# A change to a kernel

A Trainium2 kernel in raw Bass. Each change is traced through the code before it is run; then its result is given, and at the end why.

## The inputs

From the reference program:

~~~python
D_MODEL = 1024
BATCH = 1
SEQ = 1024
DEPTH = 1
GDN_HEADS = 4
GDN_HEAD_DIM = 128
GDN_WIDTH = GDN_HEADS * GDN_HEAD_DIM
GDN_CONV = 4
GDN_CHUNK = 64
DIL_HEADS = 8
DIL_HEAD_DIM = 64
DIL_WIDTH = DIL_HEADS * DIL_HEAD_DIM
DIL_PATTERNS = ((128, 1), (512, 4), (2048, 16))
BAND_BLOCK = 128
MIX_WIDTH = GDN_WIDTH + DIL_WIDTH
IN_COLS = 3 * GDN_WIDTH + GDN_WIDTH + 2 * GDN_HEADS + 3 * DIL_WIDTH
D_FF = 2816
FFN_CONV = 3
EPS = 1e-6
D_MIX = D_MODEL
D_A = D_MIX // 2
D_B = D_MIX - D_A
CHUNK = 128
H_A = 4
HD_A = D_A // H_A
H_B = 4
HD_B = D_B // H_B
CONV_W = 31
D_FF_2 = 4 * D_MODEL
IN_COLS_2 = 2 * D_A + 2 * D_B
_drawn_inputs = setup_inputs
def setup_inputs(seed=0):
    out = dict(first_inputs(seed))
    for name, value in second_inputs(seed + 1).items():
        if name != "x":
            out[name + "_2"] = value
    return out
def setup_inputs(seed=0):
    import zlib
    import numpy as np
    out = dict(_drawn_inputs(seed))
    spreads = {}
    factors = {'norm1_w': 3.159,
     'gdn_norm_w': 5.619,
     'norm2_w': 3.696,
     'sgu_ln_g_2': 4.012,
     'sgu_ln_b_2': 8.0,
     'conv_b_2': 3.793,
     'conv_ln_g_2': 2.751,
     'conv_ln_b_2': 7.267}
    for name, (base, spread) in spreads.items():
        noise = np.random.default_rng([zlib.crc32(name.encode()), seed]).standard_normal(out[name].shape)
        drawn = base * np.exp(spread * noise) if base else spread * noise
        out[name] = __import__('jax').numpy.asarray(drawn.astype(out[name].dtype))
    for name, factor in factors.items():
        out[name] = (out[name] * factor).astype(out[name].dtype)
    return out
~~~

## The kernel

This version passes the check below. Parts that the changes do not touch are left out, as marked.

~~~python
from contextlib import ExitStack
import numpy as np
import concourse.bass as bass
from concourse import mybir
F32 = mybir.dt.float32
F32R = mybir.dt.float32r
ACT = mybir.ActivationFunctionType
ALU = mybir.AluOpType
AX_X = mybir.AxisListType.X
P = 128
D = 1024
S = 1024
KT = D // P
TT = S // P
HALF = 512
EPS = 1e-6
# ... lines 17 to 24 left out
U_QKVB, U_QKV, U_Z, U_OUT1 = 0, 12, 24, 28
# ... lines 26 to 28 left out
C_N1, C_N2, C_NF, C_M1, C_M2, C_MF, C_CONV, C_CB, C_LG, C_LB = 0, 8, 16, 24, 32, 40, 48, 96, 100, 104
C_GN, C_FF01, C_FF2, C_C31 = 108, 128, 256, 384
C_SG, C_SB = 109, 113
T_EQ, T_IK, T_BP, T_G, T_NGC, T_NGAM, T_GE, T_KE, T_N = 0, 4, 8, 12, 16, 20, 24, 28, 32
# ... lines 33 to 60 left out
        self.tile, self.bank, self.act = {}, {}, {}
        self.singles, self.groups, self.shared = [], [], []
        self.at, self.matmul_us, self.vector_us = U_OUT1, 0.0, 0.0
# ... lines 64 to 85 left out
    def prep(self, k):
        if k < U_DENSE:
            self.put("high" if k in self.kept else "prep", k)
# ... lines 89 to 125 left out
    def down(self, f, a, p, stats=None):
# ... lines 127 to 146 left out
    def square(self, r, k):
        return ([("acc", r, k - 2)] if k >= 3 else []) + [("sq", r, k)]
# ... lines 149 to 264 left out
class Mixers:
    TILES = (4, 7, 0, 3), (5, 6, 1, 2)
# ... lines 267 to 380 left out
    def place(self):
        engine = {name: e for e, names in self.ON.items() for name in names}
        after = {stage: [] for stage in self.needs}
# ... lines 384 to 395 left out
        turn = {name: 0 for name in families}
# ... lines 397 to 399 left out
        self.at = {}
# ... lines 401 to 432 left out
def program(nc, a, out):
    ctx = ExitStack()
    with ctx:
# ... lines 436 to 439 left out
        def sb(name, shape, dt=F32, where=ctx):
            return where.enter_context(nc.sbuf_tensor(name, shape, dt))
        def sem(name):
            return ctx.enter_context(nc.semaphore(name))
        PS = ctx.enter_context(nc.psum_tensor("PS", [P, 8, HALF], F32))
        def acc(s):
            return PS[:, 2 * s:2 * s + 2, :].rearrange("p a b -> p (a b)")
# ... lines 447 to 450 left out
        par = sb("par", [P, 512])
        ident = sb("ident", [P, P])
        triu = sb("triu", [P, P])
        ones = sb("ones", [P, P])
        small = sb("small", [P, 256])
        bahl, baw = sb("bahl", [P, 8, 16], F32R), sb("baw", [P, 8, 8])
        bah, bal = bahl[:, :, 0:8], bahl[:, :, 8:16]
        tab = sb("tab", [P, TT, T_N])
        raw = sb("raw", [P, 2, D])
        wh, wl = sb("wh", [P, 4, D], F32R), sb("wl", [P, 4, D], F32R)
        hh, hl = sb("hh", [P, KT, S], F32R), sb("hl", [P, KT, S], F32R)
# ... lines 462 to 478 left out
        with ExitStack() as z:
            xin = sb("xin", [P, TT, D], where=z)
            pack = sb("pack", [P, 4, P], where=z)
        with ExitStack() as z:
            st = sb("st", [P, 4, S], where=z)
            cacc = sb("cacc", [P, 2, S], where=z)
            sqb = sb("sqb", [P, S], where=z)
            tmpt = cacc[:, 0, 0:HALF].rearrange("p (a b) -> p a b", b=64)
        with ExitStack() as z:
# ... lines 488 to 494 stand in the diff
            tail = sb("tail", [P, 2 * FF1, 2], where=z)
            gc, uc = sb("gc", [P, HALF], where=z), sb("uc", [P, HALF], where=z)
            nacc, sq = sb("nacc", [P, HALF], where=z), sb("sq", [P, HALF], where=z)
# ... lines 498 to 501 left out
            sgwt, bias = sb("sgwt", [P, GH, P], where=z), sb("bias", [P, GH, P], where=z)
            sgb, cs = sb("sgb", [P, HALF], where=z), sb("cs", [P, HALF], where=z)
        def whs(slot):
# ... lines 505 to 512 stand in the diff
            return 1 if r in (N_B, F_B, F_B + 1, N_B2, O_B) else 0
        def sums(r):
            return vg[:, 0] if r in (N_A, N_A2) else nacc[:]
# ... lines 516 to 539 left out
        def out_tile(t):
            return (vg if t < 2 else vt)[:, 2 * (t % 2):2 * (t % 2) + 2, :].rearrange("p a n -> p (a n)")
        def sent_before(k):
# ... lines 543 to 550 stand in the diff
            o_sq o_v o_sd o_r on_ready ot_mm og_ready oh_ready ol_ready
            vt_mm vb_ready s_mm s_max s_neg s_exp rd_ready s_even p_mm p_evac pv_mm b_hi b_lo
            x_done u_evac f_one f_two f_silu a_f a_hi a_lo r_relu d_mm q_sq q_acc q_cols q_v q_sd q_diag q_spread q_R
# ... lines 554 to 557 left out
        w_loaded = [sem(f"w_loaded{i}") for i in range(2)]
# ... lines 559 to 562 left out
        tile_moved = [sem(f"tile_moved{i}") for i in range(4)]
# ... lines 564 to 566 left out
        w_in, w_out, w_up, w_down = a["w_in"][0], a["w_out"][0], a["w_up"][0], a["w_down"][0]
        w_in2, w_out2, w_ff1, w_ff2 = a["w_in_2"][0], a["w_out_2"][0], a["w_ff1_2"][0], a["w_ff2_2"][0]
        def cols(w, c):
            return w.rearrange("(k p) n -> p k n", p=P)[:, :, bass.ds(c, P)]
# ... lines 571 to 584 left out
        def _(sp):
            def load(k, src, m=0, i=0, down=False):
                if k >= 2:
# ... lines 588 to 600 stand in the diff
            sp.dma_start(pack[C_CONV:C_CONV + 48, 0],
                         a["conv_qkv_w"][0].rearrange("a (r p) -> (a r) p", p=P)).then_inc(s["pack_loaded"], 16)
            for name, lo in (("conv_b_2", C_CB), ("conv_ln_g_2", C_LG), ("conv_ln_b_2", C_LB),
                             ("sgu_ln_g_2", C_SG), ("sgu_ln_b_2", C_SB)):
                sp.dma_start(pack[lo:lo + 4, 0], a[name][0].rearrange("(r p) -> r p", p=P)).then_inc(s["pack_loaded"], 16)
            sp.dma_start(pack[C_GN:C_GN + 1, 0], a["gdn_norm_w"]).then_inc(s["pack_loaded"], 16)
            ff = a["ffn_conv_w"][0].rearrange("a (r p) -> (a r) p", p=P)
# ... lines 608 to 617 stand in the diff
                    load(U_QKV + u, cols(w_in, (4 * i + u) * P), 4, i)
            def chunk(c):
                if c >= 2:
                    sp.wait_ge(s["og_ready"], c - 1)
                sp.dma_start(ch[:, c % 2], qkvz_s[:, :, c * P:(c + 1) * P]).then_inc(ch_loaded[c % 2], 16)
            def pair(i):
                if i >= 2:
                    sp.wait_ge(s["s_mm"], 12 * (i - 1))
                sp.dma_start(qkvb[i % 2][:], qkvb_s.rearrange("p (m t) s -> p m t s", m=3)[:, :, i, :]).then_inc(pair_loaded[i % 2], 16)
            for n in range(2):
                load(U_Z + n, cols(w_in, 1536 + P * n))
            sp.wait_ge(s["x_spilled"], 16)
# ... lines 630 to 663 left out
            def load(k, src, down=False):
                if k - 2 in kept:
                    sp.wait_ge(s["w_hi"], k - 1)
                else:
                    sp.wait_ge(s["w_lo"], dense.split_before(k - 1))
                dst = raw[:, k % 2] if down else raw[:, k % 2].rearrange("p (k n) -> p k n", k=KT)
                sp.dma_start(dst, src).then_inc(w_loaded[k % 2], 16)
                back(k - 1)
# ... lines 672 to 677 left out
            for stage in dense.order:
# ... lines 679 to 696 left out
                elif stage[0] == "group" and stage[4] == 0:
                    k, p = unit_of[("down",) + stage[1:4]], stage[3]
                    for m in range(2):
                        load(k + m, rows(w_down if stage[1] == 1 else w_ff2, (2 * p + m) * P), down=True)
            back(U_DENSE - 1)
            for b in range(4):
# ... lines 703 to 717 stand in the diff
            for i in range(3):
                for u in range(4):
                    pool.wait_ge(s["st_written"], 13 + u + 4 * i)
                    pool.dma_start(qkvz_s[:, bass.ds(4 * i + u, 1), :], st[:, u:u + 1]).then_inc(st_free[u], 16)
            nc.gpsimd.memset(G["TTf"][:], 0.0).then_inc(s["consts_set"], 1)
            nc.gpsimd.memset(G["St"][:], 0.0).then_inc(s["s_ready"], 1)
            for n in range(4):
                pool.wait_ge(s["st_written"], U_Z + n + 1)
                pool.dma_start(qkvz_s[:, 12 + n], st[:, n]).then_inc(st_free[n], 16)
            for b in range(4):
                pool.wait_ge(st_free[b], 16 * 7)
            pool.wait_ge(s["x_spilled"], 16)
# ... lines 730 to 732 left out
            for stage in dense.order:
# ... lines 734 to 744 left out
                elif stage[0] == "fturn":
                    a_, t = stage[1:]
                    pool.wait_ge(s["fin_evac"], count("fin_evac", *stage))
                    at = a_ * HALF + t * P
                    pool.dma_start(out[0, at:at + P, :], out_tile(t)).then_inc(out_moved[t], 16)
        @block.scalar
        def _(act):
            A = nc.scalar.activation
            def prep(k, slot, m=0, i=0):
                act.wait_ge(w_loaded[k % 2], 16 * (k // 2 + 1) + 8 * m * i)
# ... lines 755 to 797 stand in the diff
                      scale=par[:, bass.ds(C_CONV + 36 + 4 * i + u, 1)]).then_inc(s["tap0"], 1)
                    act.wait_ge(s["conv"], 12 * i + 3 * u + 3)
                    act.wait_ge(st_free[u], 48 + 16 * i)
                    if i < 2:
                        A(st[:, u], cacc[:, u % 2], ACT.Silu).then_inc(s["silu"], 1)
                        act.wait_ge(s["silu"], 4 * i + u + 1)
                        if i or u:
                            act.wait_ge(s["col_mm"], 4 * i + u)
# ... lines 806 to 819 stand in the diff
                    A(tmpt[:, 1], tmpt[:, 0], ACT.Sqrt).then_inc(s["tab_act"], 1)
                    act.wait_ge(s["tab_dve"], 2)
# ... lines 822 to 830 stand in the diff
                if name == "gam":
                    act.wait_ge(s["d_ready"], c + 1)
                    if c:
                        act.wait_ge(s["qd_ready"], c)
                    A(G["gam"][:], heads(1), ACT.Exp).then_inc(s["gam_ready"], 1)
                elif name == "E":
                    act.wait_ge(s["d_ready"], c + 1)
                    A(G["E"][:], G["E"][:], ACT.Exp).then_inc(s["e_ready"], 1)
# ... lines 839 to 885 left out
                elif name == "exp":
# ... lines 887 to 889 left out
                    A(soft(j)[:, e, 0:n], soft(j)[:, e, 0:n], ACT.Exp, bias=ac[:, 1, 2 * j + e:2 * j + e + 1],
                      accum_out=ac[:, 2, 2 * j + e:2 * j + e + 1]).then_inc(s["s_exp"], 1)
# ... lines 892 to 897 left out
                elif name == "pt":
                    j, m, e = stage[2:]
                    lo, hi, _ = mixers.keys(c, j, m)
# ... lines 901 to 905 left out
                elif name == "bhi":
                    j = stage[2]
                    at = mixers.TILES[p][j] * P
# ... lines 909 to 911 left out
            def evacuate(stage, dst, col, free, done_before):
                name, a_, j = stage
                J = j if name == "gate" else FF1 + j
                bank = PS[:, bank_of[stage][0], :]
# ... lines 916 to 930 left out
            for stage in dense.order:
# ... lines 932 to 1006 left out
                elif name == "dev":
# ... lines 1008 to 1013 left out
                    A(cs[:], vt[:, t], ACT.Square, bias=small[:, 40 + t:41 + t],
                      accum_out=small[:, 48 + t:49 + t]).then_inc(s["v_ssq"], 1)
# ... lines 1016 to 1057 left out
                elif name == "fcols":
                    act.wait_ge(s["q_v"], count("q_v", *stage))
                    A(small[:, 136:140], small[:, 128:132], ACT.Sqrt).then_inc(s["q_sd"], 1)
        @block.vector
        def _(dve):
            V_ = nc.vector
            TTo, STT, TS = V_.tensor_tensor, V_.scalar_tensor_tensor, V_.tensor_scalar
            chain = [0]
            def done(ins):
                chain[0] += 1
                ins.then_inc(s["v_chain"], 1)
                dve.wait_ge(s["v_chain"], chain[0])
# ... lines 1070 to 1135 stand in the diff
                            dve.wait_ge(s["conv"], 12 * i + 3 * u + d - 1)
# ... lines 1137 to 1143 stand in the diff
            dve.wait_ge(s["rows_loaded"], 32)
            TS(tmpt[:, 0].rearrange("p (t c) -> p t c", c=8), PS[:, 7, 0:96].rearrange("p (t c) -> p t c", c=12)[:, :, 1:9],
               EPS, None, ALU.add).then_inc(s["tab_dve"], 1)
# ... lines 1147 to 1152 left out
            STT(tmpt[:, 4, 32:64], tmpt[:, 4, 0:32], -1.0, tmpt[:, 4, 0:32], ALU.mult, ALU.max).then_inc(s["tab_dve"], 1)
            dve.wait_ge(s["tab_act"], 4)
# ... lines 1155 to 1169 left out
            done(TS(w, tmpt[:, 4, 0:32], 0.0, None, ALU.max))
            done(STT(pl, pl, 2.0, w, ALU.mult, ALU.add))
            done(STT(tab[:, :, T_G:T_G + 4], pl.rearrange("p (t c) -> p t c", c=4), -1.0,
# ... lines 1173 to 1180 stand in the diff
            done(V_.tensor_copy(ge, PS[:, 5, 32:64].rearrange("p (t c) -> p t c", c=4)))
            TTo(ke, ge, ngc, ALU.add).then_inc(s["tab_dve"], 1)
            dve.wait_ge(s["tab_act"], 7)
# ... lines 1184 to 1189 stand in the diff
                    last = STT(out[:, h], in0[:, h], tab[:, c, col + h:col + h + 1], in1(h), op0, op1)
                return last
            for stage in mixers.order["dve"]:
                name, c = stage[:2]
                p, i = c % 2, c // 2
                if name == "D":
# ... lines 1196 to 1198 left out
                    by_head(G["E"], heads(1), T_NGC, c, lambda h: neg[:], ALU.add, ALU.add).then_inc(s["d_ready"], 1)
# ... lines 1200 to 1278 left out
                elif name == "ttr":
                    j, m, e = stage[2:]
                    lo, hi, n = mixers.keys(c, j, m)
# ... lines 1282 to 1305 left out
                elif name == "blo":
                    j = stage[2]
                    at = mixers.TILES[p][j] * P
# ... lines 1309 to 1317 left out
            for stage in dense.order:
                name, a_ = stage[0], (stage[1] if len(stage) > 1 else None)
                bank = bank_of[stage][0] if stage in bank_of else None
# ... lines 1321 to 1344 left out
                elif name == "two":
                    J = stage[2]
                    dst = gc if J < FF1 else uc
# ... lines 1348 to 1371 left out
                elif name == "ax":
# ... lines 1373 to 1376 left out
                    col = (C_N2 if r in (N_A, N_B) else C_M1 if r in (F_A + 1, F_B + 1) else C_M2) + k
# ... lines 1378 to 1467 left out
                elif name == "fturn":
# ... lines 1469 to 1473 left out
                    two = PS[:, final_bank(a_, t):final_bank(a_, t) + 2, :].rearrange("p a n -> p (a n)")
                    STT(out_tile(t), two, small[:, 144 + t:145 + t], cg[:].rearrange("p a n -> p (a n)")[:, 0:D],
                        ALU.mult, ALU.mult).then_inc(s["fin_evac"], 1)
# ... lines 1477 to 1490 stand in the diff
                            last = mm(acc(bank)[:, t * HALF:(t + 1) * HALF], w(slot)[:, cut],
                                      h[:, kk, t * HALF:(t + 1) * HALF], start=kk == order[0] and n == 0,
                                      stop=kk == order[-1] and n == 2)
                last.then_inc(s["w_used"], 1)
            def down(k, slot, b, count, xw, m=0, i=0):
                pe.wait_ge(s["w_lo"], k + 1 + m * i)
                pe.wait_ge(s["a_lo"], count)
                for t in range(KT):
                    pe.wait_ge(s["x_written"], xw + t - 1)
                    cut = slice(t * P, t * P + P)
                    for n, (w, h) in enumerate(((whs, fh), (whs, fl), (wls, fh))):
                        for q in range(2):
                            last = mm(acc(2 + t % 2)[:, q * HALF:(q + 1) * HALF], w(slot)[:, cut],
                                      h[:, b, q * HALF:(q + 1) * HALF], start=n == 0, stop=n == 2)
                    last.then_inc(s["d_mm" if t < KT - 1 else "w_used"], 1)
            def columns(src, dst, stop):
# ... lines 1507 to 1522 stand in the diff
                    free(t)
                    for kk in range(KT):
                        cut = slice(kk * P, kk * P + P)
                        for n, (w, h) in enumerate(((wh, hh), (wl, hh), (wh, hl))):
# ... lines 1527 to 1553 stand in the diff
                    unit(U_QKV + u, u, u % 2, 4, i)
                    if 0 < 4 * i + u <= 8:
                        pe.wait_ge(s["st_written"], 12 + 4 * i + u)
# ... lines 1557 to 1559 left out
                        last.then_inc(s["col_mm"], 1)
# ... lines 1561 to 1566 left out
            last.then_inc(s["ba_mm"], 1)
            for n in range(4):
                pe.wait_ge(s["st_written"], U_Z + n - 1)
                unit(U_Z + n, n, n % 2)
                if n == 0:
                    pe.wait_ge(s["ba_copied"], 1)
                    for t in range(TT):
                        last = tr(PS[:, 6, 16 * t:16 * t + 16], cacc[0:16, 1, t * P:(t + 1) * P], ident[0:16, 0:16])
                    last.then_inc(s["ba_mm"], 1)
                elif n == 2:
                    pe.wait_ge(s["tab_dve"], 3)
                    mm(PS[:, 5, 0:32], triu[:], tab[:, :, T_G:T_G + 4], start=True, stop=True)
                    mm(PS[:, 5, 32:64], ones[:], tab[:, :, T_G:T_G + 4], start=True, stop=True).then_inc(s["tab_mm"], 1)
            def four(bank, left, right):
                for h in range(GH):
                    last = mm(heads(bank)[:, h], left[:, h], right[:, h], start=True, stop=True)
# ... lines 1583 to 1595 left out
            for stage in mixers.order["pe"]:
                name, c = stage[:2]
                p, i = c % 2, c // 2
                q_, k_, v_ = ch[:, p, 0:4], ch[:, p, 4:8], ch[:, p, 8:12]
                if name == "gc":
# ... lines 1601 to 1607 stand in the diff
                elif name == "kk":
                    pe.wait_ge(s["gam_ready"], c + 1)
# ... lines 1610 to 1637 left out
                elif name == "join":
                    pe.wait_ge(s["lev_u"], 7 * c + 7)
                    for h in range(GH):
                        last = mm(corner[0:64, h], G["U"][64:128, h], G["TTT"][64:128, 1, h], start=True, stop=True)
                    last.then_inc(s["lev_w"], 1)
                elif name == "qk":
# ... lines 1644 to 1650 stand in the diff
                    pe.wait_ge(s["at_ready"], c + 1)
                    turn_tiles(2, k_).then_inc(s["kT_mm"], 1)
# ... lines 1653 to 1679 left out
                    turn_tiles(2, G["on"]).then_inc(s["ot_mm"], 1)
                elif name == "vt":
                    pe.wait_ge(pair_loaded[i % 2], 16 * (i // 2 + 1))
# ... lines 1683 to 1689 stand in the diff
                elif name == "sc":
                    j, m = stage[2:]
                    lo, hi, _ = mixers.keys(c, j, m)
                    at, k = mixers.TILES[p][j] * P, step(c, j, m)
# ... lines 1694 to 1697 left out
                    for e in range(2):
                        rows_ = slice(64 * e, 64 * e + 64)
# ... lines 1700 to 1702 left out
                elif name == "tr":
                    j, m = stage[2:]
                    lo, hi, _ = mixers.keys(c, j, m)
# ... lines 1706 to 1713 left out
                elif name == "pv":
                    j, m = stage[2:]
                    lo, hi, n = mixers.keys(c, j, m)
# ... lines 1717 to 1746 left out
            def half_unit(stage, a_):
                k, bank = unit_of[stage], PS[:, bank_of[stage][0], :]
# ... lines 1749 to 1758 left out
            def down_group(stage):
                fn, a_, p, t = stage[1:]
                k, bank = unit_of["down", fn, a_, p], PS[:, bank_of[stage][0], :]
# ... lines 1762 to 1844 left out
    at = np.arange(P)
    row, col = at[:, None] % 64, at[None, :64]
# ... lines 1847 to 1864 left out
~~~

## The check

Each version is built for the chip and then run in the instruction-level simulator with its race detector on. The run must end, and the outputs must be finite and agree with the reference within bounds. A version can fail by a data race, a semaphore race, a deadlock, NaN or inf, wrong values, a read of memory that it has not written, or a refusal by the build. The simulator fills memory that was never written with NaN and refuses most reads of bytes that still belong to an earlier tile.

## Change 1, to the kernel above

~~~diff
--- before.py
+++ after.py
@@ -488,7 +488,7 @@
             sb("before_sqt", [P, 11, S], where=z)
             sqt = sb("sqt", [P, 2, S], where=z)
             diag = sb("diag", [P, TT, P], where=z)
-            hf = sb("hf", [P, 2, S], where=z)
+            Rb = sb("Rb", [P, S], where=z)
         with ExitStack() as z:
             fh, fl = sb("fh", [P, 3, HALF], F32R, where=z), sb("fl", [P, 3, HALF], F32R, where=z)
             ubuf = sb("ubuf", [P, HALF + 2], where=z)
@@ -505,8 +505,6 @@
             return wh[:, slot]
         def wls(slot):
             return wl[:, slot]
-        def normed(k):
-            return (hf if k // 2 % 2 == 0 else sqt)[:, k % 2]
         def span(a):
             return slice(a * HALF, a * HALF + HALF)
         def half_of(r):
@@ -543,8 +541,8 @@
             return sum(1 for m in sent if m < k and m % 4 == k % 4)
         def final_bank(a, t):
             return 6 if a == 0 else (6, 0, 2, 4)[t]
-        names = """const_loaded rows_loaded pack_loaded par_mm par_ready consts_set xt_mm x_written x_spilled w_hi w_lo
-            w_used n_sq n_v n_sd n_diag n_R n_x n_hi n_lo n_lo_odd v_chain tap0 conv silu
+        names = """const_loaded rows_loaded pack_loaded n1_loaded par_mm par_ready consts_set xt_mm x_written x_spilled w_hi w_lo
+            w_used n_sq n_v n_sd n_diag n_R n_hi n_lo scaled x_one r_copied v_chain tap0 conv silu
             col_mm ba_loaded ba_hi ba_lo ba_mm ba_copied st_written phase_end tab_dve tab_act tab_mm tables_loaded
             gc_mm d_ready gam_ready e_ready kk_mm lt_ready i_ready lev_l lev_u lev_w lev_t tf_ready tx_ready
             z_loaded qk_mm at_ready kT_mm ke_ready vT_mm v_ready qd_ready ks_mm r_ready u_mm u_ready o_mm su_mm s_ready
@@ -588,13 +586,9 @@
                     sp.wait_ge(s["w_lo"], k - 1 + m * i)
                 dst = raw[:, k % 2] if down else raw[:, k % 2].rearrange("p (k n) -> p k n", k=KT)
                 sp.dma_start(dst, src).then_inc(w_loaded[k % 2], 16)
-            for i in range(4):
-                sp.dma_start(xin[:, 2 * i:2 * i + 2], a["x"][0].rearrange("(t p) d -> p t d", p=P)[:, 2 * i:2 * i + 2])\
-                    .then_inc(tile_moved[i], 16)
-            for dst, src in ((ident, a["c_ident"]), (triu, a["c_triu"])):
-                sp.dma_start(dst[:], src).then_inc(s["const_loaded"], 16)
-            n = 0
-            for name, lo in (("norm1_w", C_N1), ("norm2_w", C_N2), ("final_norm_w", C_NF), ("norm1_g_2", C_M1),
+            sp.dma_start(ident[:], a["c_ident"]).then_inc(s["const_loaded"], 16)
+            sp.dma_start(pack[C_N1:C_N1 + 8, 0], a["norm1_w"][0].rearrange("(r p) -> r p", p=P)).then_inc(s["n1_loaded"], 16)
+            for name, lo in (("norm2_w", C_N2), ("final_norm_w", C_NF), ("norm1_g_2", C_M1),
                              ("norm2_g_2", C_M2), ("final_g_2", C_MF)):
                 v = a[name] if len(a[name].shape) == 1 else a[name][0]
                 sp.dma_start(pack[lo:lo + 8, 0], v.rearrange("(r p) -> r p", p=P)).then_inc(s["pack_loaded"], 16)
@@ -608,10 +602,12 @@
             sp.dma_start(pack[0:88, 1], ff[0:88, :]).then_inc(s["pack_loaded"], 16)
             sp.dma_start(pack[0:44, 2], ff[88:132, :]).then_inc(s["pack_loaded"], 16)
             sp.dma_start(pack[0:124, 3], a["conv_w_2"][0].rearrange("a (r p) -> (a r) p", p=P)).then_inc(s["pack_loaded"], 16)
+            load(U_QKVB + 1, cols(w_in, 2056 + P))
+            sp.dma_start(triu[:], a["c_triu"]).then_inc(s["const_loaded"], 16)
             for dst, src in ((small[:, 0:4], a["dt_bias"][0]), (small[:, 4:8], a["a_log"][0])):
                 sp.dma_start(dst, src.partition_broadcast(P)).then_inc(s["rows_loaded"], 16)
             sp.dma_start(baw[:], w_in.rearrange("(k p) n -> p k n", p=P)[:, :, 2048:2056]).then_inc(s["ba_loaded"], 16)
-            for n in range(12):
+            for n in range(2, 12):
                 load(U_QKVB + n, cols(w_in, 2056 + P * n))
             for i in range(3):
                 for u in range(4):
@@ -703,15 +699,10 @@
                 sp.wait_ge(out_moved[b], 32)
         @block.gpsimd
         def _(pool):
-            def norm_halves(q):
-                for k in range(1, KT, 2):
-                    pool.wait_ge(s["n_hi"], KT * q + k + 1)
-                    nc.gpsimd.tensor_tensor(hl[:, k], normed(k), hh[:, k].bitcast(F32), ALU.subtract).then_inc(s["n_lo_odd"], 1)
             nc.gpsimd.memset(ones[:], 1.0).then_inc(s["consts_set"], 1)
-            pool.wait_ge(s["const_loaded"], 32)
-            pool.wait_ge(s["x_written"], KT)
+            pool.wait_ge(s["x_written"], 12)
+            pool.wait_ge(s["x_one"], 4)
             pool.dma_start(x_s, x[:]).then_inc(s["x_spilled"], 16)
-            norm_halves(0)
             for n in range(12):
                 pool.wait_ge(s["st_written"], n + 1)
                 pool.dma_start(qkvb_s[:, n], st[:, n % 4]).then_inc(st_free[n % 4], 16)
@@ -755,43 +746,71 @@
                 if k >= 4:
                     act.wait_ge(s["w_used"], k - 3 + m * i)
                 A(whs(slot), raw[:, k % 2], ACT.Copy).then_inc(s["w_hi"], 1)
-            def square(r, k, xbase):
-                act.wait_ge(s["x_written"], xbase + k + 1)
-                if k >= 3:
-                    act.wait_ge(s["n_acc"], 7 * (r - 1) + k - 2)
-                A(sqt[:, k % 2] if k else nacc[:], x[:, k], ACT.Square).then_inc(s["n_sq"], 1)
-            def norm_root(r):
-                act.wait_ge(s["n_v"], r + 1)
-                A(small[:, 16:24], small[:, 8:16], ACT.Sqrt).then_inc(s["n_sd"], 1)
-            def norm_stats(r, xbase):
-                for k in range(KT):
-                    square(r, k, xbase)
-                norm_root(r)
-            def norm_halves(q):
-                for k in range(KT):
-                    act.wait_ge(s["n_x"], KT * q + k + 1)
-                    A(hh[:, k], normed(k), ACT.Copy).then_inc(s["n_hi"], 1)
-            for t in range(TT):
+            def square(t):
                 act.wait_ge(tile_moved[t // 2], 16)
                 if t:
                     act.wait_ge(s["n_sq"], t)
-                A(acc(3), xin[:, t], ACT.Square, accum_out=small[:, 200 + t:201 + t]).then_inc(s["n_sq"], 1)
-            norm_root(0)
+                A(sqt[:, t % 2], xin[:, t], ACT.Square, accum_out=small[:, 200 + t:201 + t]).then_inc(s["n_sq"], 1)
+            def copied(j):
+                if 8 <= j < 12:
+                    act.wait_ge(s["x_one"], j - 7)
+                else:
+                    act.wait_ge(s["x_written"], j + 1 if j < 8 else j - 3)
+            def copy(k):
+                act.wait_ge(s["xt_mm"], KT + k + 1)
+                A(x[:, k, span(1)], PS[:, 4 + k % 4, :], ACT.Copy).then_inc(s["x_one"], 1)
+            def high(j):
+                copied(j)
+                k, half = j % KT, span(j // KT)
+                A(hh[:, k, half], x[:, k, half], ACT.Copy, scale=par[:, C_N1 + k:C_N1 + k + 1]).then_inc(s["n_hi"], 1)
+            def tokens_in(i):
+                act.dma_start(xin[:, 2 * i:2 * i + 2], a["x"][0].rearrange("(t p) d -> p t d", p=P)[:, 2 * i:2 * i + 2])\
+                    .then_inc(tile_moved[i], 16)
+            tokens_in(0)
+            tokens_in(1)
+            act.dma_start(raw[:, 0].rearrange("p (k n) -> p k n", k=KT), cols(w_in, 2056)).then_inc(w_loaded[0], 16)
+            tokens_in(2)
+            tokens_in(3)
+            square(0)
+            square(1)
+            square(2)
             prep(0, 0)
-            norm_halves(0)
+            act.wait_ge(s["par_ready"], 1)
+            for j in range(4):
+                high(j)
             prep(1, 1)
+            high(4)
+            high(5)
+            square(3)
+            high(6)
+            high(7)
+            square(4)
+            for k in range(4):
+                copy(k)
+                high(KT + k)
+                if k == 1:
+                    square(5)
+            square(6)
+            high(12)
+            high(13)
+            square(7)
+            high(14)
+            high(15)
+            act.wait_ge(s["n_v"], 1)
+            A(small[:, 16:24], small[:, 8:16], ACT.Sqrt).then_inc(s["n_sd"], 1)
             act.wait_ge(s["ba_loaded"], 16)
             A(bah, baw[:], ACT.Copy).then_inc(s["ba_hi"], 1)
             for n in range(12):
                 prep(n + 2, (n + 2) % 4)
-                act.wait_ge(s["w_used"], n + 1)
+                act.wait_ge(s["scaled"], n + 1)
                 if n >= 4:
                     act.wait_ge(st_free[n % 4], 16 * (n // 4))
-                A(st[:, n % 4], acc(n % 2), ACT.Copy, scale=(0.125 if n < 4 else 1.0)).then_inc(s["st_written"], 1)
+                A(st[:, n % 4], acc(n % 2 if n != 2 else 2), ACT.Copy, scale=(0.125 if n < 4 else 1.0)).then_inc(s["st_written"], 1)
+            act.wait_ge(s["par_ready"], 5)
             for i in range(3):
                 for u in range(4):
                     prep(U_QKV + u + 2, (u + 2) % 4, 4, i)
-                    act.wait_ge(s["w_used"], U_QKV + u + 1 + 4 * i)
+                    act.wait_ge(s["scaled"], U_QKV + u + 1 + 4 * i)
                     if i == 2 and u >= 2:
                         act.wait_ge(s["st_written"], 11 + 4 * i + u)
                     A(cacc[:, u % 2], acc(u % 2), ACT.Copy,
@@ -806,14 +825,18 @@
                         A(sqb[:], st[:, u], ACT.Square).then_inc(s["st_written"], 1)
                     else:
                         A(st[:, u], cacc[:, u % 2], ACT.Silu).then_inc(s["st_written"], 1)
-            act.wait_ge(s["ba_mm"], 1)
+            act.wait_ge(s["scaled"], U_Z + 1)
             act.wait_ge(s["st_written"], U_Z)
             A(cacc[0:16, 1, :], acc(2)[0:16], ACT.Copy).then_inc(s["ba_copied"], 1)
             for n in range(4):
                 prep(U_Z + n + 2, (n + 2) % 4)
-                act.wait_ge(s["w_used"], U_Z + n + 1)
+                if n == 3:
+                    act.wait_ge(s["tab_dve"], 4)
+                    for dst, src, sign in ((T_NGAM, T_NGC, -1.0), (T_GE, T_GE, 1.0), (T_KE, T_KE, 1.0)):
+                        A(tab[:, :, dst:dst + 4], tab[:, :, src:src + 4], ACT.Exp, scale=sign).then_inc(s["tab_act"], 1)
+                act.wait_ge(s["scaled"], U_Z + n + 2)
                 act.wait_ge(st_free[n], 96)
-                A(st[:, n], acc(n % 2), ACT.Silu).then_inc(s["st_written"], 1)
+                A(st[:, n], sqb[:], ACT.Silu).then_inc(s["st_written"], 1)
                 if n == 0:
                     act.wait_ge(s["rows_loaded"], 32)
                     act.wait_ge(s["tab_dve"], 1)
@@ -822,9 +845,6 @@
                     A(tmpt[:, 3, 0:32], tmpt[:, 2, 0:32], ACT.Sigmoid).then_inc(s["tab_act"], 1)
                     A(tmpt[:, 5, 0:32], tmpt[:, 4, 32:64], ACT.Exp, scale=-1.0).then_inc(s["tab_act"], 1)
                     A(small[:, 24:28], small[:, 4:8], ACT.Exp).then_inc(s["tab_act"], 1)
-            act.wait_ge(s["tab_dve"], 4)
-            for dst, src, sign in ((T_NGAM, T_NGC, -1.0), (T_GE, T_GE, 1.0), (T_KE, T_KE, 1.0)):
-                A(tab[:, :, dst:dst + 4], tab[:, :, src:src + 4], ACT.Exp, scale=sign).then_inc(s["tab_act"], 1)
             for stage in mixers.order["act"]:
                 name, c = stage[:2]
                 p, i = c % 2, c // 2
@@ -1070,66 +1090,67 @@
             def prep(k, slot, m=0, i=0):
                 dve.wait_ge(s["w_hi"], k + 1 + m * i)
                 TTo(wls(slot), raw[:, k % 2], whs(slot).bitcast(F32), ALU.subtract).then_inc(s["w_lo"], 1)
-            def add_square(r, k):
-                if k < 1:
-                    return
-                dve.wait_ge(s["n_sq"], KT * r + k + 1)
-                if k > 1:
-                    dve.wait_ge(s["n_acc"], 7 * (r - 1) + k - 1)
-                TTo(nacc[:], nacc[:], sqt[:, k % 2], ALU.add).then_inc(s["n_acc"], 1)
-            def norm_inverse(r):
-                if r:
-                    dve.wait_ge(s["n_cols"], r)
-                else:
-                    dve.wait_ge(s["n_sq"], TT)
-                TS(small[:, 8:16], PS[:, 5, 0:8] if r else small[:, 200:208], 1.0 / D, EPS, ALU.mult, ALU.add).then_inc(s["n_v"], 1)
-                dve.wait_ge(s["n_sd"], r + 1)
+            def copy(j):
+                dve.wait_ge(s["xt_mm"], j + 1)
+                V_.tensor_copy(x[:, j % KT, span(j // KT)], PS[:, 4 + j % 4, :]).then_inc(s["x_written"], 1)
+            def low(j):
+                k, half = j % KT, span(j // KT)
+                dve.wait_ge(s["n_hi"], j + 1)
+                STT(hl[:, k, half], x[:, k, half], par[:, C_N1 + k:C_N1 + k + 1], hh[:, k, half].bitcast(F32),
+                    ALU.mult, ALU.subtract).then_inc(s["n_lo"], 1)
+            def norm_mean():
+                dve.wait_ge(s["n_sq"], TT)
+                TS(small[:, 8:16], small[:, 200:208], 1.0 / D, EPS, ALU.mult, ALU.add).then_inc(s["n_v"], 1)
+            def norm_diagonal():
+                dve.wait_ge(s["n_sd"], 1)
                 done(V_.reciprocal(small[:, 24:32], small[:, 16:24]))
-            def norm_diagonal(r):
-                norm_inverse(r)
                 TTo(diag[:], again(ident[:], TT), first(small[:, 24:32], P), ALU.mult).then_inc(s["n_diag"], 1)
-            def norm_factor(r):
-                norm_diagonal(r)
-                dve.wait_ge(s["n_R"], r + 1)
-            def norm_halves(q, col):
-                for k in range(KT + 1):
-                    if k < KT:
-                        if k >= 4:
-                            dve.wait_ge(s["n_lo" if k % 2 == 0 else "n_lo_odd"], KT // 2 * q + k // 2 - 1)
-                        STT(normed(k), x[:, k], par[:, col + k:col + k + 1], acc(3), ALU.mult, ALU.mult).then_inc(s["n_x"], 1)
-                    if k % 2 == 1:
-                        dve.wait_ge(s["n_hi"], KT * q + k)
-                        TTo(hl[:, k - 1], normed(k - 1), hh[:, k - 1].bitcast(F32), ALU.subtract).then_inc(s["n_lo"], 1)
-            def norm_in_place(col, r=None):
-                for k in range(KT):
-                    STT(x[:, k], x[:, k], par[:, col + k:col + k + 1], acc(3), ALU.mult, ALU.mult).then_inc(s["x_written"], 1)
-                    if r is not None:
-                        add_square(r, k - 1)
-                if r is not None:
-                    add_square(r, KT - 1)
-            dve.wait_ge(s["const_loaded"], 32)
+            def by_token_scale(dst, src, k):
+                dve.wait_ge(s["w_used"], k)
+                TTo(dst, src, Rb[:], ALU.mult).then_inc(s["scaled"], 1)
             dve.wait_ge(s["par_mm"], 1)
-            V_.tensor_copy(par[:, 0:117], PS[:, 4, 0:117]).then_inc(s["par_ready"], 1)
-            V_.tensor_copy(par[:, 128:216], PS[:, 4, 128:216]).then_inc(s["par_ready"], 1)
-            V_.tensor_copy(par[:, 256:300], PS[:, 4, 256:300]).then_inc(s["par_ready"], 1)
-            V_.tensor_copy(par[:, 384:508], PS[:, 4, 384:508]).then_inc(s["par_ready"], 1)
-            for k in range(KT):
-                dve.wait_ge(s["xt_mm"], k + 1)
-                V_.tensor_copy(x[:, k], acc(k % 2)).then_inc(s["x_written"], 1)
-                if k == 3:
-                    norm_diagonal(0)
+            V_.tensor_copy(par[:, 0:8], PS[:, 0, 0:8]).then_inc(s["par_ready"], 1)
+            dve.wait_ge(s["par_ready"], 1)
+            for j in range(4):
+                copy(j)
             prep(0, 0)
+            for j in range(4, 8):
+                copy(j)
+            low(0)
+            prep(1, 1)
+            for j in range(1, 8):
+                low(j)
+            copy(12)
+            low(8)
+            copy(13)
+            low(9)
+            copy(14)
+            copy(15)
+            norm_mean()
+            low(10)
+            low(11)
+            norm_diagonal()
+            for j in range(12, 16):
+                low(j)
             dve.wait_ge(s["n_R"], 1)
-            dve.wait_ge(s["par_ready"], 4)
-            norm_halves(0, C_N1)
-            prep(1, 1)
+            V_.tensor_copy(Rb[:], acc(3)).then_inc(s["r_copied"], 1)
+            dve.wait_ge(s["r_copied"], 1)
             dve.wait_ge(s["ba_hi"], 1)
             TTo(bal, baw[:], bah.bitcast(F32), ALU.subtract).then_inc(s["ba_lo"], 1)
             for n in range(12):
                 prep(n + 2, (n + 2) % 4)
+                by_token_scale(acc(n % 2 if n != 2 else 2), acc(n % 2 if n != 2 else 2), n + 1)
+                if n == 4:
+                    dve.wait_ge(s["par_mm"], 2)
+                    V_.tensor_copy(par[:, 8:117], PS[:, 6, 8:117]).then_inc(s["par_ready"], 1)
+                    V_.tensor_copy(par[:, 128:216], PS[:, 6, 128:216]).then_inc(s["par_ready"], 1)
+                    V_.tensor_copy(par[:, 256:300], PS[:, 6, 256:300]).then_inc(s["par_ready"], 1)
+                    V_.tensor_copy(par[:, 384:508], PS[:, 6, 384:508]).then_inc(s["par_ready"], 1)
+                    dve.wait_ge(s["par_ready"], 5)
             for i in range(3):
                 for u in range(4):
                     prep(U_QKV + u + 2, (u + 2) % 4, 4, i)
+                    by_token_scale(acc(u % 2), acc(u % 2), U_QKV + 4 * i + u + 1)
                     dve.wait_ge(s["tap0"], 4 * i + u + 1)
                     for d in range(1, 4):
                         if d > 1:
@@ -1137,7 +1158,12 @@
                         STT(cacc[:, u % 2, d:S], acc(u % 2)[:, 0:S - d],
                             par[:, bass.ds(C_CONV + 12 * (3 - d) + 4 * i + u, 1)], cacc[:, u % 2, d:S],
                             ALU.mult, ALU.add).then_inc(s["conv"], 1)
+            dve.wait_ge(s["ba_mm"], 1)
+            TTo(acc(2)[0:16], acc(2)[0:16], Rb[0:16], ALU.mult).then_inc(s["scaled"], 1)
             prep(U_Z + 2, 2)
+            dve.wait_ge(s["st_written"], U_Z)
+            dve.wait_ge(s["col_mm"], 8)
+            by_token_scale(sqb[:], acc(0), U_Z + 1)
             dve.wait_ge(s["st_written"], U_Z)
             dve.wait_ge(s["col_mm"], 8)
             dve.wait_ge(s["ba_mm"], 2)
@@ -1173,8 +1199,11 @@
                      again(small[:, 24:28], TT), ALU.mult, ALU.mult))
             dve.sem_inc(s["tab_dve"], 1)
             prep(U_Z + 3, 3)
-            for n in range(2):
-                prep(U_OUT1 + n, n)
+            dve.wait_ge(s["st_written"], U_Z + 1)
+            by_token_scale(sqb[:], acc(1), U_Z + 2)
+            prep(U_OUT1, 0)
+            dve.wait_ge(s["st_written"], U_Z + 2)
+            by_token_scale(sqb[:], acc(0), U_Z + 3)
             dve.wait_ge(s["tab_mm"], 1)
             ge, ke, ngam, ngc = (tab[:, :, n:n + 4] for n in (T_GE, T_KE, T_NGAM, T_NGC))
             done(TS(ngc, PS[:, 5, 0:32].rearrange("p (t c) -> p t c", c=4), -1.0, None, ALU.mult))
@@ -1184,6 +1213,9 @@
             done(TS(ngam, ngam, -1.0, None, ALU.mult))
             done(TTo(ke, ke, tab[:, :, T_BP:T_BP + 4], ALU.mult))
             TTo(identc[:], ident[:, 0:64], ident[:, 64:128], ALU.add).then_inc(s["i_ready"], 1)
+            prep(U_OUT1 + 1, 1)
+            dve.wait_ge(s["st_written"], U_Z + 3)
+            by_token_scale(sqb[:], acc(1), U_Z + 4)
             dve.wait_ge(s["tables_loaded"], 48)
             def by_head(out, in0, col, c, in1, op0, op1):
                 for h in range(GH):
@@ -1477,14 +1509,12 @@
         @block.tensor
         def _(pe):
             mm, tr = nc.tensor.matmul, nc.tensor.transpose
-            def unit(k, slot, bank, m=0, i=0, stats=None, mixed_last=False):
+            def unit(k, slot, bank, m=0, i=0, mixed_last=False):
                 pe.wait_ge(s["w_lo"], k + 1 + m * i)
                 order = [4, 5, 6, 7, 0, 1, 2, 3] if mixed_last else list(range(KT))
                 for kk in order:
                     if mixed_last and kk == 0:
                         pe.wait_ge(s["m_lo"], TT)
-                    if stats is not None:
-                        pe.wait_ge(s["n_lo" if kk % 2 == 0 else "n_lo_odd"], KT // 2 * stats + kk // 2 + 1)
                     cut = slice(kk * P, kk * P + P)
                     for n, (w, h) in enumerate(((whs, hh), (whs, hl), (wls, hh))):
                         for t in range(2):
@@ -1507,16 +1537,6 @@
                 for t in range(TT):
                     last = mm(dst(t), src[:, t * P:(t + 1) * P], ones[:, 0:1], start=True, stop=True)
                 last.then_inc(*stop)
-            def norm_columns(r):
-                pe.wait_ge(s["n_acc"], 7 * r)
-                columns(nacc, lambda t: PS[:, 5, t:t + 1], (s["n_cols"], 1))
-            def norm_factor(r):
-                if r:
-                    norm_columns(r)
-                pe.wait_ge(s["n_diag"], r + 1)
-                for t in range(2):
-                    last = mm(acc(3)[:, t * HALF:(t + 1) * HALF], ones[:], diag[:, 4 * t:4 * t + 4, :], start=True, stop=True)
-                last.then_inc(s["n_R"], 1)
             def tokens(u, dst, free):
                 pe.wait_ge(s["w_lo"], u + 4)
                 for t in range(TT):
@@ -1527,27 +1547,76 @@
                             last = mm(dst(t), h[:, kk, t * P:(t + 1) * P], w[:, :, cut], start=kk == 0 and n == 0,
                                       stop=kk == KT - 1 and n == 2)
                     yield last, t
-            pe.wait_ge(s["const_loaded"], 32)
-            pe.wait_ge(s["pack_loaded"], 16 * 16)
-            for n, r in enumerate((117, 88, 44, 124)):
-                last = tr(PS[:, 4, n * P:n * P + r], pack[0:r, n], ident[0:r, 0:r])
-            last.then_inc(s["par_mm"], 1)
-            for i in range(4):
-                pe.wait_ge(tile_moved[i], 16)
-            for k in range(KT):
-                if k >= 2:
-                    pe.wait_ge(s["x_written"], k - 1)
-                for t in range(TT):
-                    last = tr(acc(k % 2)[:, t * P:(t + 1) * P], xin[:, t, k * P:(k + 1) * P], ident[:])
+            pe.wait_ge(s["const_loaded"], 16)
+            pe.wait_ge(s["n1_loaded"], 16)
+            tr(PS[:, 0, 0:8], pack[0:8, 0], ident[0:8, 0:8]).then_inc(s["par_mm"], 1)
+            def turn(j):
+                if 4 <= j < 12:
+                    pe.wait_ge(s["x_written"], j - 3)
+                elif j >= 12:
+                    pe.wait_ge(s["x_one"], j - 11)
+                for t in range(4):
+                    at = 4 * (j // KT) + t
+                    last = tr(PS[:, 4 + j % 4, t * P:(t + 1) * P], xin[:, at, j % KT * P:(j % KT + 1) * P], ident[:])
                 last.then_inc(s["xt_mm"], 1)
+            def product(n, w, h, j, start=False, stop=False):
+                k, half = j % KT, span(j // KT)
+                return mm(PS[:, 2 * n + j // KT, :], w[:, k * P:(k + 1) * P], h[:, k, half], start=start, stop=stop)
+            def with_high(n, j):
+                pe.wait_ge(s["n_hi"], j + 1)
+                product(n, whs(n), hh, j, start=j % KT == 0)
+            def with_low(n, j):
+                pe.wait_ge(s["n_lo"], j + 1)
+                product(n, wls(n), hh, j)
+                return product(n, whs(n), hl, j, stop=j % KT == KT - 1)
+            pe.wait_ge(tile_moved[0], 16)
+            pe.wait_ge(tile_moved[1], 16)
+            for j in range(4):
+                turn(j)
+            pe.wait_ge(s["par_ready"], 1)
+            pe.wait_ge(s["w_hi"], 1)
+            for j in range(KT):
+                with_high(0, j)
+                if j < 4:
+                    turn(4 + j)
+            pe.wait_ge(tile_moved[2], 16)
+            pe.wait_ge(tile_moved[3], 16)
+            for j in range(8, 12):
+                turn(j)
+            pe.wait_ge(s["w_hi"], 2)
+            for j in range(KT):
+                with_high(1, j)
+            pe.wait_ge(s["w_lo"], 2)
+            for j in range(KT):
+                with_low(0, j)
+                with_low(1, j)
+            for j in range(KT, 2 * KT):
+                with_high(0, j)
+                with_high(1, j)
+                if j < 12:
+                    turn(4 + j)
             pe.wait_ge(s["consts_set"], 1)
-            pe.wait_ge(s["x_written"], KT)
-            pe.wait_ge(s["par_ready"], 4)
-            norm_factor(0)
-            for n in range(12):
-                if n >= 2:
-                    pe.wait_ge(s["st_written"], n - 1)
-                unit(n, n % 4, n % 2, stats=0 if n == 0 else None)
+            pe.wait_ge(s["x_written"], 12)
+            for j in range(KT, 2 * KT):
+                if j == 13:
+                    pe.wait_ge(s["n_diag"], 1)
+                    for t in range(2):
+                        last = mm(acc(3)[:, t * HALF:(t + 1) * HALF], ones[:], diag[:, 4 * t:4 * t + 4, :], start=True, stop=True)
+                    last.then_inc(s["n_R"], 1)
+                for n in range(2):
+                    last = with_low(n, j)
+                    if j == 15:
+                        last.then_inc(s["w_used"], 1)
+            unit(2, 2, 2)
+            for n in range(3, 12):
+                pe.wait_ge(s["st_written"], n - 1)
+                unit(n, n % 4, n % 2)
+                if n == 4:
+                    pe.wait_ge(s["pack_loaded"], 16 * 15)
+                    pe.wait_ge(s["r_copied"], 1)
+                    for m, rows_ in enumerate((117, 88, 44, 124)):
+                        last = tr(PS[:, 6, m * P:m * P + rows_], pack[0:rows_, m], ident[0:rows_, 0:rows_])
+                    last.then_inc(s["par_mm"], 1)
             for i in range(3):
                 for u in range(4):
                     pe.wait_ge(s["st_written"], 11 + 4 * i + u)
@@ -1601,7 +1670,7 @@
                     if c:
                         pe.wait_ge(s["lev_t"], 6 * c)
                     else:
-                        pe.wait_ge(s["st_written"], U_OUT1)
+                        pe.wait_ge(s["scaled"], U_OUT1 + 1)
                     for h in range(GH):
                         last = mm(heads(1)[:, h], tab[:, c, T_G + h:T_G + h + 1].broadcast_to([P, P]), triu[:], start=True, stop=True)
                     last.then_inc(s["gc_mm"], 1)
@@ -1644,7 +1713,7 @@
                     if c:
                         pe.wait_ge(s["og_ready"], c)
                     else:
-                        pe.wait_ge(s["st_written"], U_OUT1)
+                        pe.wait_ge(s["scaled"], U_OUT1 + 1)
                     pe.wait_ge(ch_loaded[p], 16 * (i + 1))
                     four(2, k_, q_).then_inc(s["qk_mm"], 1)
                 elif name == "kT":
@@ -1683,7 +1752,7 @@
                     if c:
                         pe.wait_ge(s["s_max"], 12 * c)
                     else:
-                        pe.wait_ge(s["st_written"], U_OUT1)
+                        pe.wait_ge(s["scaled"], U_OUT1 + 1)
                     for t in range(TT):
                         last = tr(PS[:, 3 + t // 4, (t % 4) * P:(t % 4 + 1) * P], qkvb[i % 2][:, 2, t * P:(t + 1) * P], ident[:])
                     last.then_inc(s["vt_mm"], 1)
~~~

### Trace

1. Hunks in order.
- `hf` [P,2,S] becomes `Rb` [P,S]; `normed` goes.
- Names: `n1_loaded`, `scaled`, `x_one`, `r_copied` added; `n_x`, `n_lo_odd` dropped.
- SP: `ident` first, norm1_w under `n1_loaded`, other packs, `load(U_QKVB + 1)`, then `triu` on `const_loaded`; loads run from 2.
- Pool: no norm work; the x spill waits on `x_written` 12 and `x_one` 4.
- ACT: issues the x tiles and weight unit 0; squares, copies j=8..11, `high`; evacuations wait on `scaled`; table Exps move to n==3; z comes from `sqb`.
- DVE: copies, `low`, `Rb`, 29 token scalings, `par` in two parts.
- PE: half-tile transposes in banks 4..7, units 0 and 1 interleaved in banks 0..3, R in banks 6,7, unit 2 in banks 4,5; the first mixer stages wait on `scaled` 29.

2. Transpose banks. `turn(j)` writes bank 4+j%4. j=4 waits `x_written` 1, j=8 waits 5, j=11 waits 8, and j=12 waits `x_one` 1. DVE copies 0..7 and then 12..15; ACT copies 8..11. Each overwrite therefore follows the read of its own bank. R at j==13 waits `n_diag`, which DVE raises after `copy(15)`. Unit 2 in banks 4,5 comes after `x_written` 12. No bank conflict appears.

3. Does the early interleaving lock up? PE turns 0..3, then needs `w_hi` 1 and `n_hi` 1. ACT gives both after `par_ready` 1, which DVE raises from `par_mm` 1. Turns 4..7 free DVE copies 4..7; `high(4)` to `high(7)` need `x_written` 5..8. PE's `with_low` for j<8 needs DVE `low(0..7)` and `w_lo` 2, all before `copy(12)`. `turn(12)` then needs `x_one` 1, which `copy(0)` on ACT gives after `xt_mm` 9. `norm_mean` needs `n_sq` 8; ACT's `square(7)` follows `high(13)`, which needs `x_written` 10, and DVE has issued copies through 15. `n_sd` follows `high(15)`. This chain moves.

4. Units 0..11. `w_used` is raised twice at j==15, in unit order. DVE scales acc(0), acc(1), then acc(2) for n==2. ACT evacuates after `scaled` n+1. Unit 3 rewrites acc(1) after `st_written` 2, unit 4 acc(0) after 3. The parameter transposes use bank 6 after `r_copied` 1, and `pack` sits at 32 to 34 KiB of its region, past st, cacc and sqb (28 KiB). The pack count is 5+1+5+1+2+1 = 15, equal to the `16 * 15` waited for.

5. Is the scaling valid? R depends on the token only, so `(W * norm1) @ x` times `Rb` along columns gives the old product. q/k/v outputs are scaled before the taps: `by_token_scale` precedes `tap0`, which waits on `scaled`. The ba rows are multiplied by `Rb[0:16]`. One PSUM input and one SBUF input are legal on VectorE.

6. The z part. `scaled` is 12+12 = 24, ba 25, z 26..29. ACT n waits `U_Z + n + 2` = 26, 27, 28, 29. `sqb` is reused only after `st_written` 25, 26, 27, and first after `col_mm` 8. ACT n=3 splits `prep(29)`, waits `tab_dve` 4, then does the Exps. DVE reaches `tab_dve` 4 after scaling z2 and `tab_mm` 1, and only later does `prep(U_OUT1 + 1)` wait for `w_hi` 30. No cycle. PE unit 26 waits `st_written` 25, so acc(0) has been read. Mixer use of banks 1 to 4 waits on `scaled` 29, the last read of acc(1).

7. `Rb` lives from 56 to 60 KiB of its overlay until z3 is scaled, longer than `hf` did. Whether the mixer buffers overlap it is decided by allocations left out; nothing is concluded.

8. Weight semaphores. ACT's DMA raises `w_loaded[0]` for unit 0; SP's `load(2)` first waits for `w_lo` 1, which follows ACT's wait. Each x tile has its own `tile_moved[i]`. These are ordered.

9. `const_loaded`. Before, both DMAs raised it and PE and DVE waited for 32, the full total. Now `sp.dma_start(ident[:], a["c_ident"]).then_inc(s["const_loaded"], 16)` comes first, and `sp.dma_start(triu[:], a["c_triu"]).then_inc(s["const_loaded"], 16)` later. PE waits `pe.wait_ge(s["const_loaded"], 16)`. Does anything between the two hold SP until PE has passed? Only small pack DMAs and `load(U_QKVB + 1)` lie there; `load` waits only `if k >= 2`. SP therefore issues `triu` with no wait on `ident`'s completion or on PE. Both DMAs can be in flight on one semaphore, and increments from `triu` can help meet the wait for 16. The Trainium skill's DMA page says exactly this: two in-flight DMAs sharing a semaphore can pass a partial wait early, and issue order on SP is not completion order. `n1_loaded`, split off from `pack_loaded`, gives norm1_w the separation that `ident` lacks.

10. Does `n1_loaded` close it? It counts only norm1_w's load. The next consumer, `tr(PS[:, 0, 0:8], pack[0:8, 0], ident[0:8, 0:8])`, reads `ident` on the strength of the wait for 16. It stays open.

11. Who waits for `triu`? The removed waits for 32 on PE, DVE and Pool have no replacement. The first read is `mm(PS[:, 5, 0:32], triu[:], ...)` at z n==2, after `tab_dve` 3. Later weight loads on SP prove triu's load only on the SDMA engines that they share with it and once their full count is waited for, since completion is not FIFO per issuing engine. A left-out PE line could wait for 32, but the wait for 16 would still be ambiguous.

12. Weighing. Bank traffic, counts and the algebra hold. The weak point is `const_loaded`: a wait for 16 at PE's very start with two unordered increments of 16. It is met before the read of `triu`. The expected result is a report of a semaphore race; the version survives only if the detector treats SP's DMAs as completing in order.

Verdict before the run: it fails with a semaphore race (chance of passing: 22 in 100).

### Result

The version failed with a semaphore race.

~~~text
SemaphoreRace: SP (I-70) increments semaphore 100:const_loaded from 16 to 32 and is not ordered after PE (I-10691)'s wait for it >= 16, which can be met by SP (I-52) (incremented it to 16) and also by this update: on hardware the wait may pass after either.
~~~

## Trying a fix

Step 9 found this: I-52 is the `ident` DMA, I-70 `triu`'s, I-10691 PE's wait for 16. `triu` can move to another semaphore; PE's full-count `pack_loaded` wait at n == 4 then counts it, before its read.

~~~diff
--- before.py
+++ after.py
@@ -604,5 +604,5 @@
             sp.dma_start(pack[0:124, 3], a["conv_w_2"][0].rearrange("a (r p) -> (a r) p", p=P)).then_inc(s["pack_loaded"], 16)
             load(U_QKVB + 1, cols(w_in, 2056 + P))
-            sp.dma_start(triu[:], a["c_triu"]).then_inc(s["const_loaded"], 16)
+            sp.dma_start(triu[:], a["c_triu"]).then_inc(s["pack_loaded"], 16)
             for dst, src in ((small[:, 0:4], a["dt_bias"][0]), (small[:, 4:8], a["a_log"][0])):
                 sp.dma_start(dst, src.partition_broadcast(P)).then_inc(s["rows_loaded"], 16)
@@ -1613,5 +1613,5 @@
                 unit(n, n % 4, n % 2)
                 if n == 4:
-                    pe.wait_ge(s["pack_loaded"], 16 * 15)
+                    pe.wait_ge(s["pack_loaded"], 16 * 16)
                     pe.wait_ge(s["r_copied"], 1)
                     for m, rows_ in enumerate((117, 88, 44, 124)):
~~~

`const_loaded` keeps one increment, so its wait for 16 is exact. Fifteen packs and `triu` make 16 * 16, the full total, and PE passes that wait before z reads `triu`. SP issues `triu` without waiting on PE, so no cycle arises. A left-out wait on either semaphore could break, but none is likely. The larger risk is `Rb`, live through z at 56 to 60 KiB, where left-out mixer buffers may overlap it. Chance of passing: 77 in 100.

The patched version passed the check.

The run confirms that the race is gone; the version was not run on a chip. The patch cures the fault. PE's one wait for 16 * 16 covers the fifteen packs and `triu`, so the read of `triu` is ordered too. The parameter transposes at `n == 4` now also wait for `triu`, which they do not read. That no left-out wait uses either semaphore was a guess, and the pass agrees with it.

## Why change 1 failed

The rule decides: an increment that a wait does not count is safe if it is ordered after that wait, or after the increments that the wait counts. The load of `triu` was ordered after neither. The Trainium skill's DMA page gives the mechanism. Before the change, PE, DVE and Pool waited for 32, the full total, which no partial count could meet.

A chip could be harmed (not run). Completion is not FIFO per issuing engine, and two DMAs in flight on one semaphore can add up to 16 before `ident` has fully landed. PE could then transpose with `ident` bytes that have not landed.

The trace in hindsight. The forecast before the change's run was right, and steps 9 and 10 decided it. The counts hold: `pack_loaded` has 5+1+5+1+2+1 = 15 packs, and `scaled` reaches 12+12+1+4 = 29.

One detail in step 3 is false: ACT raises `w_hi` 1 in `prep(0, 0)`, before `act.wait_ge(s["par_ready"], 1)`, so only `n_hi` 1 comes after `par_ready` 1. The step's conclusion, that the chain moves, does not change.

Step 11's read of `triu` at z n==2 was not reported by the message. The patched version orders that read through `pack_loaded`. Step 7 left the overlay of `Rb` open because of left-out allocations; the patched version keeps `Rb` and passes in the simulator. Step 12's condition about the detector is settled: it does not take SP's DMAs as completing in order.

To carry over. When a change leaves a wait counting only a part of what a shared semaphore receives, check that each increment it does not count is ordered after that wait or after the increments it counts, or move that increment to another semaphore on which the same rule holds. Check too that the other buffer's readers still wait for its load.
